# A change to a kernel

A Trainium2 kernel in raw Bass. Each change is traced through the code before it is run; then its result is given, and at the end why.

## The inputs

From the reference program:

~~~python
D_MODEL = 1024
BATCH = 1
SEQ = 256
DEPTH = 1
ATT_Q_HEADS = 8
ATT_KV_HEADS = 2
ATT_HEAD_DIM = 64
WINDOW = 128
ATT_BLOCK = 128
GLA_HEADS = 4
GLA_DK = 64
GLA_DV = 128
GLA_GATE_RANK = 16
GLA_GATE_NORMALIZER = 16.0
GLA_CHUNK = 64
N_EXPERTS = 32
TOP_K = 4
D_EXPERT = 1024
SWIGLU_LIMIT = 7.0
SWIGLU_ALPHA = 1.702
MOE_BLOCK = 128
NORM_EPS = 1e-6
ATT_WIDTH = ATT_Q_HEADS * ATT_HEAD_DIM
ATT_KV_WIDTH = ATT_KV_HEADS * ATT_HEAD_DIM
GLA_K_WIDTH = GLA_HEADS * GLA_DK
GLA_V_WIDTH = GLA_HEADS * GLA_DV
MIX_WIDTH = ATT_WIDTH + GLA_V_WIDTH
IN_SPLITS = (ATT_WIDTH, ATT_KV_WIDTH, ATT_KV_WIDTH, GLA_K_WIDTH, GLA_K_WIDTH, GLA_V_WIDTH, GLA_V_WIDTH, GLA_GATE_RANK)
IN_WIDTH = 2 * ATT_WIDTH + 2 * ATT_KV_WIDTH + 2 * GLA_K_WIDTH + 2 * GLA_V_WIDTH + GLA_GATE_RANK - ATT_WIDTH
D_FF = 2816
A_HEADS = 8
A_HEAD_DIM = 64
A_WIDTH = A_HEADS * A_HEAD_DIM
MOBA_BLOCK = 256
MOBA_TOPK = 3
Q_CHUNK = 64
G_GROUPS = 8
G_CHUNK = 128
G_WIDTH = 512
G_GROUP_DIM = G_WIDTH // G_GROUPS
def setup_inputs(seed=0):
    out = dict(first_inputs(seed))
    for name, value in second_inputs(seed + 1).items():
        if name != "x":
            out[name + "_2"] = value
    return out
def setup_inputs(seed=0):
    import zlib
    import numpy as np
    out = dict(_drawn_inputs(seed))
    spreads = {}
    factors = {'g_post_mix': 4.626,
     'g_post_ffn': 8.0,
     'g_gla_norm': 2.715,
     'sinks': 4.359,
     'b_router': 3.606,
     'b_mlp1': 7.807,
     'b_mlp2': 8.0,
     'ffn1_norm_2': 2.792,
     'mix_norm_2': 2.812,
     'gmlp_ln_g_2': 8.0,
     'gmlp_ln_b_2': 45.82,
     'gmlp_b_s_2': 3.798,
     'b_gate_2': 8.0,
     'ffn2_norm_2': 3.149}
    for name, (base, spread) in spreads.items():
        noise = np.random.default_rng([zlib.crc32(name.encode()), seed]).standard_normal(out[name].shape)
        drawn = base * np.exp(spread * noise) if base else spread * noise
        out[name] = __import__('jax').numpy.asarray(drawn.astype(out[name].dtype))
    for name, factor in factors.items():
        out[name] = (out[name] * factor).astype(out[name].dtype)
    return out
~~~

## The kernel

This version passes the check below. Parts that the changes do not touch are left out, as marked.

~~~python
from contextlib import ExitStack
import concourse.bass as bass
from concourse import mybir
F32 = mybir.dt.float32
F32R = mybir.dt.float32r
U32 = mybir.dt.uint32
I32 = mybir.dt.int32
ALU = mybir.AluOpType
ACT = mybir.ActivationFunctionType
AX = mybir.AxisListType
P = 128
S = 256
D = 1024
TT = S // P
# ... lines 15 to 22 left out
E, TOPK = 32, 4
CAP = 64
MAXB = S // CAP
MAXOVER = S * TOPK // CAP
# ... lines 27 to 33 left out
RAW, PAIRS = 4, 3
N_ADA = 6 * 4
N_MIX1 = N_ADA + 10 + 4
N_MOE = 6
C_MOE = N_MIX1
C_FFN1 = C_MOE + N_MOE * E
C_MIX2 = C_FFN1 + 3 * FB
C_FFN2 = C_MIX2 + 26
N_FFN = 3 * FB
def build(nc, a, out):
    ctx = ExitStack()
    with ctx:
        sb = lambda name, shape, dt=F32: ctx.enter_context(nc.sbuf_tensor(name, shape, dt))
# ... lines 47 to 57 left out
        gains = sb("gains", [P, 4, D])
# ... lines 59 to 64 left out
        before = sb("before", [P, P])
# ... lines 66 to 84 left out
        ring2 = sb("ring2", [P, RAW, 2048])
        w_hi, w_lo = sb("w_hi", [P, PAIRS, 2048], F32R), sb("w_lo", [P, PAIRS, 2048], F32R)
# ... lines 87 to 157 left out
        gt = (HT[:].rearrange("p k s -> p (k s)").rearrange("p (s t n) -> p s t n", s=2, t=TT),
              gains[:, 1:3, :].rearrange("p a (t n) -> p a t n", t=TT))
# ... lines 160 to 188 left out
        ys = gains[:, 0, 0:HALF]
# ... lines 190 to 196 left out
        weights_used = sem("weights_used")
        over_landed = [sem(f"over_landed{s}") for s in range(SLOTS)]
        over_used = sem("over_used")
        load_x, load_c, load_small = sem("load_x"), sem("load_c"), sem("load_small")
        load_gains2 = sem("load_gains2")
        load_bada2, load_gains1, load_gains3 = sem("load_bada2"), sem("load_gains1"), sem("load_gains3")
        load_moe, load_mix2, load_wr = sem("load_moe"), sem("load_mix2"), sem("load_wr")
# ... lines 204 to 213 left out
        mix_x, mix_h = sem("mix_x"), sem("mix_h")
# ... lines 215 to 237 left out
        row_ps, row_sg, row_fa, row_turn = sem("row_ps"), sem("row_sg"), sem("row_fa"), sem("row_turn")
# ... lines 239 to 246 left out
        landed2 = [sem(f"landed2_{s}") for s in range(RAW)]
        hi_ready = sem("hi_ready")
        lo_ready = sem("lo_ready")
# ... lines 250 to 252 left out
        m2_pe, m2_dve, m2_act, m2_pool = sem("m2_pe"), sem("m2_dve"), sem("m2_act"), sem("m2_pool")
# ... lines 254 to 273 left out
        over.used, over.landed, over.used0 = over_used, over_landed, SLOTS
# ... lines 275 to 277 left out
        def raw(n):
            if n < C_MOE:
                return ring1[:, n % RAW1, :]
            return ring2[:, (n - C_FFN1) % RAW, :]
        slot_k1 = lambda n: raw(n).rearrange("p (k n) -> p k n", k=1)
        slot_k2 = lambda n: raw(n).rearrange("p (k n) -> p k n", k=2)
        expert_slot = lambda j, k: ring[:, j, :].rearrange("p (k n) -> p k n", k=k)
        slot_k4 = lambda n: raw(n).rearrange("p (k n) -> p k n", k=4)
        slot_k8 = lambda n: raw(n).rearrange("p (k n) -> p k n", k=8)
        def landing(n):
            if n < C_MOE:
                return landed1[n % RAW1], 16 * (n // RAW1 + 1)
            return landed2[(n - C_FFN1) % RAW], 16 * ((n - C_FFN1) // RAW + 1)
# ... lines 291 to 332 left out
        def _(sp):
            def load(n, chunk):
                view, src = chunk
                if n >= C_FFN1:
                    sp.wait_ge(lo_ready, n - C_FFN1 + 1)
                elif n >= RAW1:
                    left(n - RAW1)
                sp.dma_start(view(n)[:, :, 0:src.shape[2]], src).then_inc(landing(n)[0], 16)
            def left(n):
                if n in SPLIT1:
                    sp.wait_ge(lo1_ready, SPLIT1.index(n) + 1)
                else:
                    sp.wait_ge(weights_used, used1(n))
# ... lines 346 to 354 left out
            for j in range(N_MOE):
# ... lines 356 to 358 left out
                if 2 * j + 1 >= RAW1:
                    sp.wait_ge(weights_used, C_MOE)
                sp.dma_start(*expert_chunk(0, j)).then_inc(landed[j], 16)
            with sp.Fori(0, E - 1) as i:
                for j in range(N_MOE):
                    sp.wait_ge(weights_used, i * N_MOE + (C_MOE + j + 1))
                    sp.dma_start(*expert_chunk(i + 1, j)).then_inc(landed[j], 16)
            sp.wait_ge(r_dve, R_LIST)
            n_over = sp.value_load(listi[0:1, 32:33], min_val=0, max_val=MAXOVER)
            sp.sem_inc(over_used, SLOTS)
            with sp.If(n_over > 0):
                with sp.Fori(0, n_over) as i:
                    e = sp.value_load(listi[0:1, bass.ds(i, 1)], min_val=0, max_val=E - 1)
                    for j in range(N_MOE):
                        sp.wait_ge(weights_used, C_FFN1 - N_MOE + j + 1)
                        sp.wait_ge(over_used, i * N_MOE + (j + 1))
                        sp.dma_start(*expert_chunk(e, j)).then_inc(over_landed[j], 16)
            def ffn(c0, wg, wu, wd):
                def put(n, dst, src, i):
                    need = n - C_FFN1 + 1
                    sp.wait_ge(lo_ready, need if i is None else i * (3 * FFN_UNROLL) + need)
                    sp.dma_start(dst(n), src).then_inc(landing(n)[0], 16)
                def gate_up(b, i=None):
                    at = b * 256 if i is None else i * (256 * FFN_UNROLL) + b * 256
                    put(gate_chunk(c0, b), slot_k8, kp(wg)[:, :, bass.ds(at, 256)], i)
                    put(up_chunk(c0, b), slot_k8, kp(wu)[:, :, bass.ds(at, 256)], i)
                def down(b, i=None):
                    at = b * 256 if i is None else i * (256 * FFN_UNROLL) + b * 256
                    put(down_chunk(c0, b), slot_k2, kp(wd[bass.ds(at, 256), :]), i)
                gate_up(0)
                gate_up(1)
                down(0)
                with sp.Fori(0, FFN_LOOPS) as i:
                    for b in FFN_LOOP:
                        gate_up(b, i)
                        down(b - 1, i)
                for b in FFN_TAIL:
                    gate_up(b)
                    down(b - 1)
                down(FB - 1)
            sp.wait_ge(over_used, n_over * N_MOE + RING_2)
            sp.wait_ge(weights_used, C_FFN1 - N_MOE + RING_2)
            sp.sem_inc(lo_ready, RAW)
            ffn(C_FFN1, a["ffn1_w_gate_2"][0], a["ffn1_w_up_2"][0], a["ffn1_w_down_2"][0])
            for n, c in enumerate(chunks_mix2()):
                load(C_MIX2 + n, c)
            ffn(C_FFN2, a["ffn2_w_gate_2"][0], a["ffn2_w_up_2"][0], a["ffn2_w_down_2"][0])
            for t in range(TT):
                for hf in range(2):
                    cols = slice(hf * HALF, (hf + 1) * HALF)
                    sp.wait_ge(out_ready, 2 * t + hf + 1)
                    sp.dma_start(out[0, t * P:(t + 1) * P, cols], H[:, t, cols]).then_inc(stored, 16)
            sp.wait_ge(stored, 16 * 2 * TT)
        @block.gpsimd
        def _(pool):
            steps = [0]
            def step(ins):
                ins.then_inc(consts, 1)
                steps[0] += 1
            def select(t, pattern, op, fill, base, cm):
                step(pool.affine_select(out=t, in_=t, compare_op=op, fill=fill, base=base,
                                        pattern=pattern, channel_multiplier=cm))
            row = lambda v: v.partition_broadcast(P)
            step(pool.memset(ident[:], 0.0))
            pool.wait_ge(consts, steps[0])
            select(ident[:], [[-1, P]], ALU.not_equal, 1.0, 0, 1)
            assert steps[0] == N_IDENT
            for m, v in ((causal0, 0.0), (window1, 0.0), (causal1, 0.0), (glamask, 1.0),
                         (before, 1.0), (restart, 1.0)):
                step(pool.memset(m[:], v))
            step(pool.iota(iota[:], [[1, S]], base=0, channel_multiplier=0, allow_small_or_imprecise_dtypes=True))
            step(pool.iota(jgrid[:], [[1, MAXOVER], [0, E]], base=0, channel_multiplier=0,
                           allow_small_or_imprecise_dtypes=True))
            pool.wait_ge(consts, steps[0])
            select(causal0[:], [[-1, P]], ALU.is_ge, NEG, 0, 1)
            select(window1[:], [[-1, S]], ALU.is_ge, NEG, P, 1)
            select(causal1[:], [[-1, S]], ALU.is_ge, NEG, P, 1)
            select(glamask[:], [[1, P]], ALU.is_ge, 0.0, 0, -1)
            select(before[:], [[1, P]], ALU.is_gt, 0.0, 0, -1)
            pool.wait_ge(consts, steps[0])
            select(window1[:], [[1, S]], ALU.is_gt, NEG, 0, -1)
            select(glamask[:, CH:P], [[0, CH]], ALU.is_ge, 0.0, -CH, 1)
            step(pool.memset(restart[:].rearrange("p (c j) -> p c j", j=CH)[:, :, 0:1], 0.0))
            assert steps[0] == N_CONST
            pool.wait_ge(weights_used, used1(in1("ada", 0, 4)))
            pool.dma_start(gb[:, 0:2], a["b_gla_gate"].rearrange("o (k p) -> p (o k)", p=P),
                           allow_slow_non_contiguous=True).then_inc(load_small, 16)
            pool.dma_start(ggn, row(a["g_gla_norm"][0])).then_inc(load_small, 16)
            pool.dma_start(vec[:, 136:144], row(a["sinks"][0])).then_inc(load_small, 16)
            pool.dma_start(brt, row(a["b_router"][0])).then_inc(load_small, 16)
            pool.dma_start(gup, a["w_gla_gate_up"][0]).then_inc(load_small, 16)
            pool.wait_ge(weights_used, used1(in1("gk")))
            for m in range(2, 6):
                pool.dma_start(mod[:, m, :], row(a["b_ada"][0, m * D:(m + 1) * D])).then_inc(load_bada2, 16)
            for m, g in ((1, "g_post_mix"), (2, "g_pre_ffn"), (3, "g_post_ffn")):
                pool.dma_start(gains[:, m, :], row(a[g][0])).then_inc(load_gains1, 16)
            pool.wait_ge(gla_pe, 6)
            pool.dma_start(wr, kp(a["w_router"][0])).then_inc(load_wr, 16)
            pool.wait_ge(ada_ps, N_ADA_PS)
            for g in range(4):
                pool.dma_start(b1[g * E:(g + 1) * E, :], a["b_mlp1"][0]).then_inc(load_moe, 16)
            pool.dma_start(b2, a["b_mlp2"][0]).then_inc(load_moe, 16)
            pool.wait_ge(mix_h, 2 * TT)
            for m, g in ((1, "ffn1_norm_2"), (2, "mix_norm_2")):
                pool.dma_start(gains[:, m, :], row(a[g][0])).then_inc(load_gains2, 16)
            pool.dma_start(wsr, a["gmlp_w_s_2"][0].rearrange("g i j -> i g j")).then_inc(load_mix2, 16)
            pool.dma_start(bgate, row(a["b_gate_2"][0])).then_inc(load_mix2, 16)
            pool.dma_start(lng, row(a["gmlp_ln_g_2"][0])).then_inc(load_mix2, 16)
            pool.dma_start(lnb, row(a["gmlp_ln_b_2"][0])).then_inc(load_mix2, 16)
            pool.dma_start(bsT, a["gmlp_b_s_2"][0].rearrange("g i -> i g"),
                           allow_slow_non_contiguous=True).then_inc(load_mix2, 16)
# ... lines 470 to 475 stand in the diff
                pool.dma_start(gains[:, m, :], row(src)).then_inc(load_gains3, 16)
        UNITS = [(0, 0, (0, 1, 2, 3)), (0, 1, (0, 1, 2, 3)),
                 (1, 0, (0, 1)), (1, 0, (2, 3)), (1, 1, (0, 1)), (1, 1, (2, 3))]
        NU = len(UNITS)
        SCB, TPB, OB = 4, 6, 2
        ATTN = [(qT, kT2, lambda b: b // 2, va, lambda b, par: (b // 2) * HD),
                (q2T, k2T, lambda b: b, v2, lambda b, par: (2 * b + par) * HD)]
        SCORES, PROBT = (sc, sc2), (PT, PT2)
        MASKS = ((causal0, window1), (causal0, causal1))
        @block.tensor
        def _(pe):
            def arrived(n):
                pe.wait_ge(*landing(n))
            def ada_part(i, ks, bank):
                for k in ks:
                    n = in1("ada", i, k)
                    arrived(n)
                    for g in range(4):
                        mm = pe.matmul(PS[32 * g:32 * g + 32, bank, :], cb[:, k, :], raw(n)[:, g * HALF:(g + 1) * HALF],
                                       start=(k == 0), stop=(k == KC - 1))
                    mm.then_inc(weights_used, 1)
            def ada_sum(m):
                pe.wait_ge(ada_sb, m // 2 + 1)
                if m > 2:
                    pe.wait_ge(ada_ev, 2 * (m - 2))
                for h in range(2):
                    g = 32 * (2 * (m % 2) + h)
                    pe.matmul(PS[:, 6 + h, :], ones[g:g + 1, :], apart[m // 2][g:g + 1, :],
                              start=True, stop=True).then_inc(ada_ps, 1)
            def keep_busy(n, bank):
                for _ in range(n):
                    pe.matmul(PS[:, bank, 0:P], ident[:], ones[:], start=True, stop=True)
# ... lines 508 to 518 left out
            def split(n, k, i=None):
# ... lines 520 to 523 left out
                else:
                    at = n - C_FFN1
                    need = RAW + at + 1
                    pe.wait_ge(lo_ready, need if i is None else i * (3 * FFN_UNROLL) + need)
                    pair = [w[:, at % PAIRS, :] for w in (w_hi, w_lo)]
# ... lines 529 to 743 left out
            def turn_mixed(t):
                for hf in range(2):
                    pe.wait_ge(mix_h, 2 * t + hf + 1)
# ... lines 747 to 863 left out
            pe.sem_inc(over.gather, 1)
            pe.sem_inc(over.xsps, 1)
            pe.wait_ge(r_dve, R_LIST)
            n_over = pe.value_load(listi[0:1, 32:33], min_val=0, max_val=MAXOVER)
            with pe.If(n_over > 0):
                with pe.Fori(0, n_over) as i:
                    expert_pass(over, i)
            pe.wait_ge(over.ys, n_over + 1)
# ... lines 872 to 874 left out
            def ffn(c0, f, stage, first_tile):
# ... lines 876 to 916 left out
                def first_block():
                    for t in range(TT):
                        if t:
                            turn_tile(stage, t)
                        for u, n in enumerate((gate_chunk(c0, 0), up_chunk(c0, 0))):
# ... lines 922 to 928 left out
                            mm.then_inc(weights_used if t else row_ps, 1)
# ... lines 930 to 953 left out
                first_tile()
                down_tile(FB - 1, 1, ms=(1,), last=True).then_inc(weights_used, 1)
            keep_busy(20, 7)
            for hf in range(2):
                pe.wait_ge(half_h, half_of(0, 0, hf))
                turn_half(0, hf)
                keep_busy(2 + 4 * hf, 7)
            ffn(C_FFN1, 0, 2, lambda: turn_tile(3, 0))
            for j in range(2):
                turned(3, 0, j)
                half_rows(C_MIX2 + j, j, 0, 0)
            turn_tile(3, 1)
            for j in range(2):
                turned(3, 1, j)
                half_rows(C_MIX2 + j, j, 1, 1).then_inc(weights_used, 1)
            for j in range(2):
                for t in range(TT):
                    mm = half_rows(C_MIX2 + 2 + j, j, t, 2 + t)
                mm.then_inc(weights_used, 1)
            for c in range(4):
                two_cols(C_MIX2 + 4 + c, 4 + c)
            pe.wait_ge(ev2_act, 2)
            for j in range(2):
                for t in range(TT):
                    mm = half_rows(C_MIX2 + 8 + j, j, t, t)
                mm.then_inc(weights_used, 1)
            pe.wait_ge(ev2_dve, 4)
            def gates(c):
                if c == 0:
                    pe.wait_ge(ev2_dve, 6)
                    pe.wait_ge(ev2_act, 4)
                elif c % 2 == 0:
                    pe.wait_ge(g2_dve, c // 2)
                gate_half(c)
            attention(1, gates)
            pe.wait_ge(m2_pool, 1)
            for g in range(GG):
                mm = pe.transpose(PS[:, 4 + g // 4, (g % 4) * P:(g % 4 + 1) * P], wsr[:, g, :], ident[:])
            mm.then_inc(m2_pe, 1)
            gates(6)
            gates(7)
            pe.wait_ge(m2_act, M2_WST)
            pe.wait_ge(m2_dve, M2_LN)
            for g in range(GG):
                mm = pe.matmul(PS[:, 6 + g // 4, (g % 4) * P:(g % 4 + 1) * P], wsT[:, g, :],
                               zv[:, :, g * HD:(g + 1) * HD], start=True, stop=True)
            mm.then_inc(m2_pe, 1)
            pe.wait_ge(g2_dve, 4)
            pe.wait_ge(s_olo, 4)
            att = (att_hi, att_lo)
            wide_tile(C_BR2, 0, 2, att, 0, 0)
            wide_tile(C_BR2, 0, 2, att, 1, 0).then_inc(weights_used, 1)
            wide_tile(C_BR2 + 1, 1, 2, att, 0, 0)
            pe.wait_ge(m2_dve, M2_GM)
            for k in range(4):
                for t in range(TT):
                    mm = pe.transpose(PS[:, 4 + k // 2, (k % 2) * S + t * P:(k % 2) * S + (t + 1) * P],
                                      gm[:, t, k * P:(k + 1) * P], ident[:])
            mm.then_inc(m2_pe, 1)
            wide_tile(C_BR2 + 1, 1, 2, att, 1, 0).then_inc(weights_used, 1)
            pe.wait_ge(m2_lo, 2)
            gated = (gm_hi, gm_lo)
            wide_tile(C_BR2 + 2, 0, 2, gated, 0, 4)
            wide_tile(C_BR2 + 3, 1, 2, gated, 0, 4).then_inc(tile_done, 1)
            wide_tile(C_BR2 + 2, 0, 2, gated, 1, 4).then_inc(weights_used, 1)
            wide_tile(C_BR2 + 3, 1, 2, gated, 1, 4, (0,))
            turn_tile(4, 0)
            wide_tile(C_BR2 + 3, 1, 2, gated, 1, 4, (1,)).then_inc(weights_used, 1)
            def merged(j, t, ks=range(2)):
                turned(4, t, j // 2)
                return wide_tile(C_OUT2 + j, j, 4, (HT_hi, HT_lo), t, 0, ks)
# ... lines 1025 to 1038 left out
        def _(act):
# ... lines 1040 to 1062 left out
            def high1(at):
                n = SPLIT1[at]
                act.wait_ge(*landing(n))
                if at >= PAIRS1:
                    act.wait_ge(weights_used, used1(SPLIT1[at - PAIRS1]))
                hi, value = w1_hi[:, at % PAIRS1, :], raw(n)
                if n == in1("ga"):
                    hi, value = [v.rearrange("p (k n) -> p k n", k=8)[:, :, 0:RANK] for v in (hi, value)]
                act.activation(hi, value, ACT.Copy).then_inc(hi1_ready, 1)
            def mixed_copy(t, hf):
                act.wait_ge(turn_ps, 4 + 2 * t + hf + 1)
                act.activation(HT[:, 4 * hf:4 * hf + 4, t * P:(t + 1) * P], bank4(4 + 2 * t + hf), ACT.Copy).then_inc(turn_act, 1)
# ... lines 1075 to 1089 left out
            def turned_split(stage, dst=HT_hi, tiles=range(TT)):
                for t in tiles:
                    for hf in range(2):
                        act.wait_ge(turn_ps, 4 * stage + 2 * t + hf + 1)
                        act.activation(dst[:, 4 * hf:4 * hf + 4, t * P:(t + 1) * P], bank4(4 + 2 * t + hf),
                                       ACT.Copy).then_inc(ht_hi, 1)
# ... lines 1096 to 1099 left out
            def attention(z, dst, fill):
# ... lines 1101 to 1110 left out
                def evac(u):
# ... lines 1112 to 1114 left out
                    act.activation(PROBT[z][:, u % 2, :], PS[:, TPB + u % 2, :], ACT.Copy).then_inc(s_tev[z], 1)
# ... lines 1116 to 1124 left out
                for b in range(2):
                    act.activation(dst[:, 2 * b:2 * b + 2, :], bank2(OB + b), ACT.Copy).then_inc(s_oev[z], 1)
            def ada(i):
                act.wait_ge(weights_used, used1(in1("ada", i, KC - 1)))
                act.activation(apart[i], PS[:, (0, 7, 1)[i], :], ACT.Copy).then_inc(ada_sb, 1)
# ... lines 1130 to 1142 left out
            for k in range(KC):
                act.wait_ge(v_ready, k + 1)
                act.activation(HT1_hi[:, k, :], vb[:, k, :], ACT.Copy).then_inc(ht_hi, 1)
# ... lines 1146 to 1167 left out
            for t in range(TT):
                act.activation(gv[:, t, :], PS[:, 4 + t, :], ACT.Copy).then_inc(ev1_act, 1)
            high1(7)
            act.wait_ge(gla_pe, 3)
            act.activation(k2t.rearrange("p t c -> p (t c)"), PS[:, 3, :], ACT.Copy).then_inc(gla_act, 1)
# ... lines 1173 to 1195 left out
            for b in range(2):
                act.activation(HT1_hi[:, 4 + 2 * b:6 + 2 * b, :], bank2(4 + b), ACT.Copy).then_inc(gla_act, 1)
# ... lines 1198 to 1215 left out
            for c in range(2):
                rows = slice(c * CAP, (c + 1) * CAP)
                act.activation(b1s[rows].rearrange("p h f -> p (h f)"), b1[rows].rearrange("p (f c) -> p c f", c=2)[:, c, :],
                               ACT.Copy).then_inc(bias_hi, 1)
# ... lines 1220 to 1224 left out
            def gathered(s, n):
                act.wait_ge(s.gather, n)
                act.activation(xs, PS[:, 7, :], ACT.Copy).then_inc(s.xs, 1)
            def turned_tokens(s, n):
                act.wait_ge(s.xsps, n)
                act.activation(xsT.rearrange("p q h n -> p (q h n)"), PS[:, 4, :], ACT.Copy).then_inc(s.xst, 1)
            def expert_pass(s, i):
                def sigmoid(h):
                    act.wait_ge(s.xg[h], i + 1)
                    act.activation(sg, xg, ACT.Sigmoid, scale=ALPHA).then_inc(s.sg[h], 1)
                def hidden(h, bank):
                    act.wait_ge(s.aps[h], i + 1)
                    act.activation(aT[:, h].rearrange("p a b -> p (a b)"), PS[:, bank, 0:256], ACT.Copy).then_inc(s.at[h], 1)
                sigmoid(0)
                gathered(s, i + 2)
                hidden(0, 6)
                sigmoid(1)
                hidden(1, 7)
                turned_tokens(s, i + 2)
                act.wait_ge(s.selps, i + 1)
                act.activation(selgT.rearrange("p a b -> p (a b)"), PS[:, 5, 0:S], ACT.Copy).then_inc(s.selt, 1)
                act.wait_ge(s.used, i * N_MOE + (s.used0 + N_MOE))
                act.activation(ys, PS[:, 6, :], ACT.Copy).then_inc(s.ys, 1)
            gathered(main, 1)
            turned_tokens(main, 1)
            act.wait_ge(r_pe, 3)
            act.activation(GT, PS[0:E, 3, 0:S], ACT.Copy).then_inc(r_act, 1)
            act.sem_inc(over.xs, 1)
            act.sem_inc(over.xst, 1)
            with act.Fori(0, E) as i:
                expert_pass(main, i)
            act.wait_ge(main.ys, E + 1)
            act.sem_inc(over.ys, 1)
            act.wait_ge(r_dve, R_LIST)
            n_over = act.value_load(listi[0:1, 32:33], min_val=0, max_val=MAXOVER)
            with act.If(n_over > 0):
# ... lines 1261 to 1266 stand in the diff
                    if hf:
                        act.wait_ge(mix_w, TT + t + 1)
                    act.activation(dump2[:, hf * HALF:(hf + 1) * HALF], PS[:, 2 * t + hf, :], ACT.Square, scale=D ** -0.5,
                                   accum_out=msq[:, t, hf:hf + 1]).then_inc(half_sq, 1)
                root(0, t)
            expert_squares(0)
            x_squares(1, 0)
            root(1, 0)
            expert_squares(1)
            turned_split(2, tiles=(0,))
            x_squares(1, 1)
            root(1, 1)
            warm(ACT.Silu)
            def high(n, i=None):
                at = n - C_FFN1
                act.wait_ge(landed2[at % RAW], 16 * (at // RAW + 1) + (0 if i is None else i * (16 * 3 * FFN_UNROLL // RAW)))
                if at >= PAIRS:
                    used = n - PAIRS + 1
                    act.wait_ge(weights_used, used if i is None else i * (3 * FFN_UNROLL) + used)
                act.activation(w_hi[:, at % PAIRS, :], raw(n), ACT.Copy).then_inc(hi_ready, 1)
            def ffn(c0, f):
                def silu(b, i=None):
                    need = (FB - 1) * f + b
                    act.wait_ge(ffn_gate, need if i is None else i * FFN_UNROLL + need)
                    act.activation(fs, fs, ACT.Silu).then_inc(ffn_sg, 1)
                def block_of(b, i=None):
                    for n in range(3):
                        high(c0 + 3 * b + n, i)
                    silu(b, i)
                def first_silu(t):
                    if t == 0:
                        act.wait_ge(row_ps, 2 * f + 2)
# ... lines 1299 to 1314 left out
            ffn(C_FFN1, 0)
# ... lines 1316 to 1345 left out
            for b in range(2):
                act.activation(wsT[:, 4 * b:4 * b + 4, :], bank4(4 + b), ACT.Copy).then_inc(m2_act, 1)
# ... lines 1348 to 1354 left out
            for b in range(2):
                act.activation(gm_hi[:, 2 * b:2 * b + 2, :], bank2(4 + b), ACT.Copy).then_inc(m2_act, 1)
# ... lines 1357 to 1378 left out
        def _(dve):
# ... lines 1380 to 1406 left out
            def weigh_expert_half(t, hf):
                return dve.tensor_tensor(hcol(H[:, t], hf), PS[:, 2 * t + hf, :], hcol(gains[:, 3], hf), ALU.mult)
# ... lines 1409 to 1416 left out
            def turned_split(stage, hi=HT_hi, lo=HT_lo, tiles=range(TT)):
                for t in tiles:
                    for hf in range(2):
                        part = lambda T: T[:, 4 * hf:4 * hf + 4, t * P:(t + 1) * P]
                        dve.wait_ge(ht_hi, splits_before(stage) + 2 * t + hf + 1)
                        dve.tensor_tensor(part(lo), bank4(4 + 2 * t + hf), part(hi).bitcast(F32),
                                          ALU.subtract).then_inc(ht_lo, 1)
            def low1(at):
                dve.wait_ge(hi1_ready, at + 1)
                hi, lo, value = w1_hi[:, at % PAIRS1, :], w1_lo[:, at % PAIRS1, :], raw(SPLIT1[at])
                if SPLIT1[at] == in1("ga"):
                    hi, lo, value = [v.rearrange("p (k n) -> p k n", k=8)[:, :, 0:RANK] for v in (hi, lo, value)]
                dve.tensor_tensor(lo, value, hi.bitcast(F32), ALU.subtract).then_inc(lo1_ready, 1)
            def attention_low(z, hi, lo):
                for b in range(2):
                    dve.wait_ge(s_oev[z], b + 1)
                    rows = slice(2 * b, 2 * b + 2)
                    dve.tensor_tensor(lo[:, rows, :], bank2(OB + b), hi[:, rows, :].bitcast(F32),
                                      ALU.subtract).then_inc(s_olo, 1)
# ... lines 1436 to 1440 left out
            def attention(z, fill, early=lambda u: None, first=lambda u: None):
                def masked(u):
# ... lines 1443 to 1453 left out
                    if z == 0:
                        snk = sinkb[:, blks[0]:blks[0] + nh, par]
                        link(dve.tensor_tensor(mx, mx, snk, ALU.max))
                        dve.tensor_tensor(sink, snk, mx, ALU.subtract)
# ... lines 1458 to 1498 left out
            def low_token(k):
                dve.wait_ge(ht_hi, k + 1)
                dve.tensor_tensor(HT1_lo[:, k, :], vb[:, k, :], HT1_hi[:, k, :].bitcast(F32), ALU.subtract).then_inc(ht_lo, 1)
# ... lines 1502 to 1526 left out
            link(dve.tensor_tensor(flat(tmp), flat(bc), flat(tmp), ALU.subtract))
            link(dve.tensor_tensor_scan(flat(bc), restart[:], flat(tmp), 0.0, ALU.mult, ALU.add))
            part = lambda j: bc[:, :, :, j:j + 1].to_broadcast([P, 2, NCH, CH])
            dve.tensor_tensor(tmp, bc, part(CH // 2 - 1), ALU.subtract).then_inc(gla_dve, 1)
# ... lines 1531 to 1535 left out
            dve.tensor_tensor(tmp, part(CH - 1), bc, ALU.subtract).then_inc(gla_dve, 1)
# ... lines 1537 to 1596 left out
            for b in range(2):
                dve.wait_ge(gla_act, A_MIXT - 1 + b)
                rows = slice(4 + 2 * b, 6 + 2 * b)
                dve.tensor_tensor(HT1_lo[:, rows, :], bank2(4 + b), HT1_hi[:, rows, :].bitcast(F32),
                                  ALU.subtract).then_inc(mix_lo, 1)
# ... lines 1602 to 1607 left out
            dve.tensor_tensor(gains[:, 1, :], gains[:, 1, :], mod[:, 2, :], ALU.mult)
# ... lines 1609 to 1614 left out
            link(dve.scalar_tensor_tensor(out=gains[:, 2, :], in0=mod[:, 4, :], scalar=1.0, in1=gains[:, 2, :],
# ... lines 1616 to 1619 left out
            link(dve.tensor_tensor(gains[:, 3, :], gains[:, 3, :], mod[:, 5, :], ALU.mult))
            def mixed_mean(t):
                dve.tensor_scalar(ss[:, t:t + 1], msq[:, t, 0:1], msq[:, t, 1:2], EPS, ALU.add, ALU.add).then_inc(var_ready, 1)
            def weigh_mixed(t):
                weigh = lambda hf: dve.tensor_tensor(hcol(H[:, t], hf), PS[:, 2 * t + hf, :], hcol(gains[:, 1], hf), ALU.mult)
# ... lines 1625 to 1633 left out
            def add_mixed(t):
# ... lines 1635 to 1638 left out
                for hf in range(2):
                    dve.wait_ge(mix_x, 2 * t + hf + 1)
                    dve.tensor_tensor(hcol(H[:, t], hf), hcol(X[:, t], hf), hcol(gains[:, 2], hf), ALU.mult)
# ... lines 1642 to 1644 left out
            def shift_mixed(t):
                for hf in range(2):
                    h = hcol(H[:, t], hf)
                    dve.scalar_tensor_tensor(out=h, in0=h, scalar=ss[:, t:t + 1], in1=hcol(mod[:, 3], hf),
                                             op0=ALU.mult, op1=ALU.add).then_inc(mix_h, 1)
# ... lines 1650 to 1683 left out
            for c in range(2):
# ... lines 1685 to 1687 left out
                dve.tensor_tensor(low_rows, b1[rows].rearrange("p (f c) -> p c f", c=2)[:, c, :], low_rows.bitcast(F32),
                                  ALU.subtract).then_inc(bias_lo, 1)
            dve.sem_inc(main.ys, 1)
# ... lines 1691 to 1704 left out
            row = lambda v: v[0:1]
            link(dve.tensor_scalar(row(nb), row(cnt), float(CAP), None, ALU.is_gt))
            for b in range(2, MAXB):
                link(dve.scalar_tensor_tensor(out=row(nb), in0=row(cnt), scalar=float(b * CAP), in1=row(nb),
                                              op0=ALU.is_gt, op1=ALU.add))
            link(dve.tensor_tensor_scan(row(cum), row(ones[:])[:, 0:E], row(nb), 0.0, ALU.mult, ALU.add))
            over_e = lambda v: row(v).unsqueeze(1).to_broadcast([1, MAXOVER, E])
# ... lines 1712 to 1715 left out
            link(dve.scalar_tensor_tensor(out=listf[:, MAXOVER:2 * MAXOVER], in0=jgrid3[:, :, 0], scalar=1.0,
                                          in1=listf[:, MAXOVER:2 * MAXOVER], op0=ALU.add, op1=ALU.subtract))
            link(dve.tensor_scalar(listf[:, MAXOVER:2 * MAXOVER], listf[:, MAXOVER:2 * MAXOVER], float(CAP), float(S - CAP),
                                   ALU.mult, ALU.min))
            link(dve.tensor_copy(listf[:, 32:33], row(cum)[:, E - 1:E]))
# ... lines 1721 to 1729 left out
            def expert_pass(s, i, e, first, next_e, next_first):
                dve.wait_ge(s.used, i * N_MOE + (s.used0 + 1))
                weigh(e, iota[:, first])
                select(next_e, iota[:, next_first]).then_inc(s.sel, 1)
                dve.wait_ge(s.used, i * N_MOE + (s.used0 + 4))
                for h in range(2):
                    u = PS[:, 4 + h, :]
                    dve.tensor_scalar(xg, u[0:CAP], LIMIT, None, ALU.min).then_inc(s.xg[h], 1)
                    dve.tensor_scalar(xl, u[CAP:2 * CAP], LIMIT, -LIMIT, ALU.min, ALU.max).then_inc(s.dve, 1)
                    dve.wait_ge(s.dve, i * 4 + 2 * h + 1)
                    dve.wait_ge(s.xg[h], i + 1)
                    dve.scalar_tensor_tensor(out=xl, in0=xl, scalar=1.0, in1=xg, op0=ALU.add, op1=ALU.mult).then_inc(s.dve, 1)
                    dve.wait_ge(s.dve, i * 4 + 2 * h + 2)
                    dve.wait_ge(s.sg[h], i + 1)
                    dve.tensor_tensor(aa[:, h, :], xl, sg, ALU.mult).then_inc(s.a[h], 1)
                    dve.wait_ge(s.a[h], i + 1)
            dve.wait_ge(r_dve, R_LIST)
            dve.sem_inc(over.sel, 1)
            def listed(i, last):
                e = dve.value_load(listi[0:1, bass.ds(i, 1)], min_val=0, max_val=last)
                first = dve.value_load(listi[0:1, bass.ds(i + MAXOVER, 1)], min_val=0, max_val=S - CAP)
                return e, bass.ds(first, CAP)
            with dve.Fori(0, E - 1) as i:
                expert_pass(main, i, i, slice(0, CAP), i + 1, slice(0, CAP))
            expert_pass(main, E - 1, E - 1, slice(0, CAP), *listed(0, E))
            n_over = dve.value_load(listi[0:1, 32:33], min_val=0, max_val=MAXOVER)
            with dve.If(n_over > 0):
                with dve.Fori(0, n_over) as i:
                    expert_pass(over, i, *listed(i, E - 1), *listed(i + 1, E))
            def low(n, i=None):
                at = n - C_FFN1
                dve.wait_ge(hi_ready, at + 1 if i is None else i * (3 * FFN_UNROLL) + (at + 1))
                dve.tensor_tensor(w_lo[:, at % PAIRS, :], raw(n), w_hi[:, at % PAIRS, :].bitcast(F32),
                                  ALU.subtract).then_inc(lo_ready, 1)
            def low_part(n, part):
                at, cols = n - C_FFN1, slice(part * D, (part + 1) * D)
                dve.wait_ge(hi_ready, at + 1)
                ins = dve.tensor_tensor(w_lo[:, at % PAIRS, cols], raw(n)[:, cols], w_hi[:, at % PAIRS, cols].bitcast(F32),
# ... lines 1768 to 1779 stand in the diff
                    hi, lo = [v[:, b % 2].rearrange("p a b -> p (a b)") for v in (fa_hi, fa_lo)]
                    done = (FB - 1) * f + b - 1
                    dve.wait_ge(weights_used, plus(up_chunk(c0, b) + 1, 3 * FFN_UNROLL))
                    both(fa, 6).then_inc(ffn_step, 1)
                    dve.wait_ge(ffn_sg, plus(done + 1, FFN_UNROLL))
                    dve.wait_ge(ffn_step, plus(3 * done + 1, 3 * FFN_UNROLL))
                    dve.tensor_tensor(fa, fa, fs, ALU.mult).then_inc(ffn_step, 1)
                    dve.wait_ge(ffn_step, plus(3 * done + 2, 3 * FFN_UNROLL))
                    dve.tensor_copy(hi, fa).then_inc(ffn_step, 1)
                    dve.wait_ge(ffn_step, plus(3 * done + 3, 3 * FFN_UNROLL))
                    dve.tensor_tensor(lo, fa, hi.bitcast(F32), ALU.subtract).then_inc(ffn_a, 1)
                def both(dst, bank):
                    return dve.tensor_reduce(dst.rearrange("p (m s) -> p m s", m=2),
                                             PS[:, bank:bank + 2, :].rearrange("p m (v s) -> p m s v", v=2), AX.X, ALU.add)
                def gate_sum(b, i=None):
                    used = gate_chunk(c0, b) + 1
                    dve.wait_ge(weights_used, used if i is None else i * (3 * FFN_UNROLL) + used)
                    both(fs, 4).then_inc(ffn_gate, 1)
                def block_of(b, i=None):
                    for n in range(2):
                        low(c0 + 3 * b + n, i)
                    gate_sum(b, i)
                    low(c0 + 3 * b + 2, i)
                    hidden(b, i)
                def first_product(t):
                    cols = slice(t * S, (t + 1) * S)
                    dve.wait_ge(row_sg, TT * f + t + 1)
                    dve.tensor_tensor(fa[:, cols], fs[:, cols], PS[:, t, S:2 * S], ALU.mult).then_inc(row_fa, 1)
                def first_split(t):
                    src = PS[:, 2 + t, 0:S].rearrange("p (m n) -> p m n", m=2)
                    hi, lo = [v[:, 0, :, t * P:(t + 1) * P] for v in (fa_hi, fa_lo)]
# ... lines 1811 to 1816 stand in the diff
                first_product(1)
                low(c0 + 4)
                first_split(0)
                first_split(1).then_inc(ffn_a, 1)
                gate_sum(1)
                low(c0 + 5)
                hidden(1)
                with dve.Fori(0, FFN_LOOPS) as i:
                    for b in FFN_LOOP:
                        block_of(b, i)
                for b in FFN_TAIL:
                    block_of(b)
            dve.wait_ge(acc_done, 1)
            weigh_expert_half(0, 1).then_inc(mix_w, 1)
            dve.wait_ge(half_sq, 1)
            weigh_expert_half(0, 0)
            mean(0, 0, 2)
            inverse(0, 0)
            add_expert_half(0, 0)
            add_expert_half(0, 1)
            dve.wait_ge(acc_done, 2)
            weigh_expert_half(1, 1).then_inc(mix_w, 1)
            mean(1, 0, 4)
            inverse(1, 0)
            dve.wait_ge(load_gains2, 2 * 16)
            scaled(0, gains[:, 1], half_h)
            dve.wait_ge(half_sq, 5)
            weigh_expert_half(1, 0)
            mean(0, 1, 6)
            inverse(0, 1)
            add_expert_half(1, 0)
            add_expert_half(1, 1)
            turned_split(2, tiles=(0,))
            mean(1, 1, 8)
            inverse(1, 1)
            scaled(1, gains[:, 1], half_h)
            turned_split(2, tiles=(1,))
            ffn(C_FFN1, 0)
            low(C_MIX2)
            dve.wait_ge(tile_done, 1)
            add(0, 0.5)
            mean(2, 0)
            inverse(2, 0)
            scaled(0, gains[:, 2], half_h)
            turned_split(3, tiles=(0,))
            dve.wait_ge(weights_used, C_FFN1 + N_FFN)
            add(1, 0.5)
            low(C_MIX2 + 1)
            mean(2, 1)
            inverse(2, 1)
            scaled(1, gains[:, 2], half_h)
            turned_split(3, tiles=(1,))
            for c in range(2, 7):
                low(C_MIX2 + c)
            for c, dst in enumerate((q2T, q2T, k2T, k2T)):
                dve.wait_ge(weights_used, C_MIX2 + 5 + c)
                dve.tensor_copy(dst[:, 2 * (c % 2):2 * (c % 2) + 2, :], bank2(4 + c)).then_inc(ev2_dve, 1)
                low(C_MIX2 + 7 + c)
            low(C_MIX2 + 11)
            dve.wait_ge(weights_used, C_MIX2 + 10)
            for t in range(TT):
                dve.tensor_copy(v2[:, t, :], PS[:, t, :]).then_inc(ev2_dve, 1)
            def gate(s):
                dve.wait_ge(weights_used, C_GATE2 + 2 * s + 2)
                b = bgate[:, s * HALF:(s + 1) * HALF].unsqueeze(1).to_broadcast([P, TT, HALF])
                dve.tensor_tensor(gt[s // 2][:, s % 2], PS[:, 0:2, :], b, ALU.add).then_inc(g2_dve, 1)
            dve.wait_ge(load_mix2, 5 * 16)
            attention(1, lambda u: low(C_GATE2 + 2 + u), lambda u: gate(u // 2) if u % 2 else None)
            attention_low(1, att_hi, att_lo)
            low(C_BR2)
            dve.wait_ge(ev2_act, 4)
            for t in range(TT):
                ins = dve.bn_stats(lnv[:, t, 0:6], zv[:, t, :])
            link(ins)
            for t in range(TT):
                ins = dve.bn_aggr(lnv[:, t, 6:8], lnv[:, t, 0:6])
            link(ins)
            dve.tensor_scalar(lnv[:, :, 7], lnv[:, :, 7], EPS, None, ALU.add).then_inc(m2_dve, 1)
            dve.wait_ge(m2_act, 1)
            link(dve.reciprocal(lnv[:, :, 7], lnv[:, :, 7]))
            for t in range(TT):
                link(dve.tensor_scalar(zv[:, t, :], zv[:, t, :], lnv[:, t, 6:7], lnv[:, t, 7:8], ALU.subtract, ALU.mult))
            for v, op in ((lng, ALU.mult), (lnb, ALU.add)):
                ins = dve.tensor_tensor(zv, zv, v.unsqueeze(1).to_broadcast([P, TT, GW]), op)
                if v is lng:
                    link(ins)
            ins.then_inc(m2_dve, 1)
            gate(3)
            low(C_BR2 + 1)
            dve.wait_ge(m2_pe, 2)
            for g in range(GG):
                src = PS[:, 6 + g // 4, (g % 4) * P:(g % 4 + 1) * P].rearrange("p (t d) -> p t d", t=TT)
                cols = slice(g * HD, (g + 1) * HD)
                ins = dve.scalar_tensor_tensor(out=gm[:, :, cols], in0=src, scalar=bsT[:, g:g + 1], in1=zu[:, :, cols],
                                               op0=ALU.add, op1=ALU.mult)
            ins.then_inc(m2_dve, 1)
            low(C_BR2 + 2)
            for b in range(2):
                dve.wait_ge(m2_act, M2_GMT - 1 + b)
                dve.tensor_tensor(gm_lo[:, 2 * b:2 * b + 2, :], bank2(4 + b), gm_hi[:, 2 * b:2 * b + 2, :].bitcast(F32),
                                  ALU.subtract).then_inc(m2_lo, 1)
# ... lines 1918 to 1921 left out
            low(C_BR2 + 3)
# ... lines 1923 to 1931 left out
            low(C_OUT2)
# ... lines 1933 to 1936 left out
            low(C_OUT2 + 1)
# ... lines 1938 to 1941 left out
            low(C_OUT2 + 3)
# ... lines 1943 to 1948 left out
            scaled(0, gains[:, 3], half_h)
# ... lines 1950 to 1953 left out
            low(C_FFN2 + 1)
            mean(3, 1)
            inverse(3, 1)
            scaled(1, gains[:, 3], half_h)
            turned_split(5, tiles=(1,))
            ffn(C_FFN2, 1)
            for t in range(TT):
# ... lines 1961 to 1967 left out
                scaled(t, gains[:, 0], out_ready)
# ... lines 1969 to 1981 left out
_INS = ["x", "c", "w_ada", "b_ada", "g_pre_mix", "g_post_mix", "g_pre_ffn", "g_post_ffn", "w_in", "w_gla_gate_up",
        "b_gla_gate", "g_gla_norm", "sinks", "w_out", "w_router", "b_router", "w_mlp1", "b_mlp1", "w_mlp2", "b_mlp2",
        "ffn1_norm_2", "ffn1_w_gate_2", "ffn1_w_up_2", "ffn1_w_down_2", "mix_norm_2", "w_in_2", "gmlp_ln_g_2",
# ... lines 1985 to 2000 left out
~~~

## The check

Each version is built for the chip and then run in the instruction-level simulator with its race detector on. The run must end, and the outputs must be finite and agree with the reference within bounds. A version can fail by a data race, a semaphore race, a deadlock, NaN or inf, wrong values, a read of memory that it has not written, or a refusal by the build. The simulator fills memory that was never written with NaN and refuses most reads of bytes that still belong to an earlier tile.

## Change 1, to the kernel above

~~~diff
--- before.py
+++ after.py
@@ -470,6 +470,8 @@
             pool.wait_ge(load_mix2, 5 * 16)
             pool.affine_select(out=wsr, in_=wsr, compare_op=ALU.is_ge, fill=0.0, base=0,
                                pattern=[[0, GG], [-1, P]], channel_multiplier=1).then_inc(m2_pool, 1)
+            pool.wait_ge(hi_ready, 2)
+            pool.tensor_tensor(w_lo[:, 1, :], raw(C_FFN1 + 1), w_hi[:, 1, :].bitcast(F32), ALU.subtract).then_inc(lo_ready, 1)
             pool.wait_ge(half_x, 2 * 2 * TT)
             for m, g in ((3, "ffn2_norm_2"), (0, "final_norm_2")):
                 src = a[g][0] if m == 3 else a[g]
@@ -1261,6 +1263,11 @@
                 with act.Fori(0, n_over) as i:
                     expert_pass(over, i)
             warm(ACT.Sqrt)
+            act.wait_ge(over_used, n_over * N_MOE + 5)
+            act.wait_ge(weights_used, C_FFN1 - N_MOE + 5)
+            act.wait_ge(*landing(C_FFN1 + 1))
+            act.wait_ge(hi_ready, 1)
+            act.activation(w_hi[:, 1, :], raw(C_FFN1 + 1), ACT.Copy).then_inc(hi_ready, 1)
             def expert_squares(t):
                 act.wait_ge(acc_done, t + 1)
                 for hf in range(2):
@@ -1768,12 +1775,11 @@
                                         ALU.subtract)
                 if part:
                     ins.then_inc(lo_ready, 1)
-            for n in range(C_FFN1, C_FFN1 + 2):
-                dve.wait_ge(weights_used, C_FFN1 - N_MOE + 4 + (n - C_FFN1))
-                dve.wait_ge(over_used, n_over * N_MOE + (4 + n - C_FFN1))
-                dve.wait_ge(*landing(n))
-                dve.tensor_copy(w_hi[:, n - C_FFN1, :], raw(n)).then_inc(hi_ready, 1)
-                low(n)
+            dve.wait_ge(weights_used, C_FFN1 - N_MOE + 4)
+            dve.wait_ge(over_used, n_over * N_MOE + 4)
+            dve.wait_ge(*landing(C_FFN1))
+            dve.tensor_copy(w_hi[:, 0, :], raw(C_FFN1)).then_inc(hi_ready, 1)
+            low(C_FFN1)
             def ffn(c0, f):
                 def hidden(b, i=None):
                     plus = lambda n, k: n if i is None else i * k + n
@@ -1811,6 +1817,8 @@
                     dve.wait_ge(row_turn, TT * f + t + 1)
                     link(dve.tensor_copy(hi, src))
                     return dve.tensor_tensor(lo, src, hi.bitcast(F32), ALU.subtract)
+                if f == 0:
+                    dve.wait_ge(lo_ready, RAW + 2)
                 low(c0 + 2)
                 first_product(0)
                 low(c0 + 3)
~~~

### Trace

1. The hunks, in order.
   - Pool hunk: after the `wsr` select it adds `pool.wait_ge(hi_ready, 2)` and a subtract that reads `raw(C_FFN1 + 1)` (ring2 slot 1) and `w_hi[:, 1, :]`, writes `w_lo[:, 1, :]` and increments `lo_ready`.
   - Act hunk: after `warm(ACT.Sqrt)` it adds waits on `over_used`, `weights_used`, landing of chunk C_FFN1+1 and `hi_ready` 1. It then copies into `w_hi[:, 1, :]` and increments `hi_ready`.
   - Dve hunk: the two-trip loop becomes one trip for C_FFN1 only.
   - Dve ffn hunk: for f == 0 it adds `dve.wait_ge(lo_ready, RAW + 2)` before `low(c0 + 2)`.

2. Operands of the Pool subtract. `raw(C_FFN1 + 1)` is `ring2[:, 1, :]`, [P, 2048] F32. `w_hi[:, 1, :]` is bitcast to F32 and the output is F32R of the same shape. All three are in SBUF, so the rule that GpSimd has no PSUM access is not touched. The DVE form being replaced had the same operands and types, and elementwise work on this engine is slower but available.

3. Do the bytes that Pool and Act touch exist before the first read? Ring2 slot 1 is filled by the `put` of n = C_FFN1+1 on `landed2[1]`, value 16; Act waits `landing(C_FFN1 + 1)`, which is (landed2[1], 16). `w_hi[:, 1, :]` is written by Act, and Pool waits `hi_ready` 2. The second increment can only be Act's: DVE's is the first, and Act waits for 1 before its copy. Later increments by `high(c0+2)` follow on Act in program order. These reads are covered.

4. Which waits went with the removed trip n = C_FFN1+1? Besides the `hi_ready` wait inside `low(n)`, they were `weights_used` C_FFN1 - N_MOE + 5, `over_used` n_over*N_MOE + 5, and the landing. Act now has all three with the same numbers, and `n_over` is loaded on Act before the `If`. Pool inherits them through `hi_ready` 2. Whether the split buffers share bytes with the expert ring is in lines left out, but the moved writes keep the same guards.

5. Can the new chain hang? SP passes `lo_ready` needs 1 to 4 after `sp.sem_inc(lo_ready, RAW)`, so chunks 0 to 3 load. DVE copies chunk 0, `hi_ready` = 1, and runs `low(C_FFN1)`. Act copies chunk 1, `hi_ready` = 2. Pool subtracts, and `lo_ready` reaches 4+1+1 = 6. DVE's new wait for RAW+2 = 6 is then met. Pool's earlier waits (`mix_h`, `load_mix2`) belong to earlier phases, and its `half_x` wait comes after the subtract. Act's copy stands before `expert_squares`, and its inputs do not need those squares. No cycle appears.

6. Is `hi_ready` well ordered as a semaphore? Its increments are DVE, then Act's copy after the wait for 1, then Act's `high(c0+2)` onward on the same in-order engine. `low(C_FFN1)` waits for 1, which only the DVE copy can supply first. That one is sound.

7. Is `lo_ready` equally ordered? Its values after the 4 from SP come from two engines. DVE's `low(C_FFN1)` waits `hi_ready` ≥ 1, then subtracts and increments. Pool waits `hi_ready` ≥ 2. That value needs DVE's `tensor_copy` and Act's copy, but neither follows DVE's `low`. The copy's increment releases both sides: DVE into `low(C_FFN1)`, and Act into its copy and then Pool. Pool's other waits before the subtract, such as `mix_h` and `load_mix2`, concern earlier phases. Nothing printed makes Pool's increment come after the increment of `low(C_FFN1)`.

8. The consumers of value 5. On PE, `split` for at = 0 has `need = RAW + at + 1` = 5 and `pe.wait_ge(lo_ready, need)`, after which it uses `w_lo[:, 0, :]`. That 5 is meant to be DVE's increment. If Pool finishes first, 4+1 = 5 is reached with `w_lo[:, 0, :]` unfinished. On SP, the fifth `put`, down(0), has n - C_FFN1 + 1 = 5 and loads into ring2 slot (4 % 4) = 0, the slot `low(C_FFN1)` is still reading. SP's wait accepts either increment; PE's stands behind its `half_h` waits, which DVE raises only after `low(C_FFN1)`.

9. Does the added DVE wait close this? `dve.wait_ge(lo_ready, RAW + 2)` holds later DVE increments (7 onward) behind Pool's, so value 6 means both are done and every value above 6 is by DVE alone. PE's wait for at = 1, need 6, requires both increments and is safe. The wait comes after both increments have been issued, so it says nothing about which of them makes 5.

10. Would timing hide it? By the Trainium skill's rates, a 2048-element fp32 DVE `tensor_tensor` takes about 2.3 µs, an Act copy of that length near 1.9 µs, and a GpSimd two-input add about 4.5 µs. DVE would normally increment first, so numbers would probably come out right. Timing is not an ordering, though; the same skill states that the engines run in parallel and synchronise only through semaphores. A detector working from order alone sees two unordered increments below a wait.

11. Remaining place: slot 1 reuse. SP's put of n = C_FFN1+5 into ring2 slot 1 needs `lo_ready` 6, which includes Pool's increment, and that increment follows Act's read of the slot. Landed2[1] reaches 32 only after that, so Act's wait for 16 is unambiguous.

12. Weighing. Operands, landings and the chain of waits hold, and no hang is seen. The fault is `lo_ready` = 5, which either DVE's `low(C_FFN1)` or Pool's subtract may supply while SP waits for it. The data hazard on ring2 slot 0 follows from that ambiguous wait and needs the less likely order, whereas the unordered increments are there on every schedule. The forecast is a semaphore race.

Verdict before the run: it fails with a semaphore race (chance of passing: 8 in 100).

### Result

The version failed with a semaphore race.

~~~text
SemaphoreRace: Pool (I-644) increments semaphore 205:lo_ready from 5 to 6 and is not ordered after SP (I-304)'s wait for it >= 5, which can be met by DVE (I-6003) (incremented it to 5) and also by this update: on hardware the wait may pass after either.
~~~

## Trying a fix

Steps 7 and 8 found this fault: semaphore 205:lo_ready stands at 4 from SP, SP (I-304) waits for 5, and Pool (I-644), recorded as 5 to 6, is not ordered after DVE (I-6003). Pool can wait for RAW + 1 before its subtract.

~~~diff
--- before.py
+++ after.py
@@ -472,4 +472,5 @@
                                pattern=[[0, GG], [-1, P]], channel_multiplier=1).then_inc(m2_pool, 1)
             pool.wait_ge(hi_ready, 2)
+            pool.wait_ge(lo_ready, RAW + 1)
             pool.tensor_tensor(w_lo[:, 1, :], raw(C_FFN1 + 1), w_hi[:, 1, :].bitcast(F32), ALU.subtract).then_inc(lo_ready, 1)
             pool.wait_ge(half_x, 2 * 2 * TT)
~~~

Only SP's 4 and the DVE increment can satisfy Pool's new wait for 5, since later DVE increments stand behind the wait for 6. Pool's increment is then ordered after every increment counted by a wait for 5, on SP and on PE. DVE reaches `low(C_FFN1)` without needing the Pool subtract, so no cycle appears. A byte overlap in left-out lines or Pool's float32r result could still hide a second fault, but the moved guards match the old ones, so a pass is likely. Chance of passing: 90 in 100.

The patched version passed the check.

The pass confirms that the chain of waits closes and that no second fault in the check was hidden behind the first; the patched version was not run on a chip. The patch cures the fault. Pool's subtract now starts only after `low(C_FFN1)`, so the overlap of those two subtracts is given up, while Act's copy may still overlap `low(C_FFN1)`. The moved work stays on Act and Pool, and no other printed place needs the same mend.

## Why change 1 failed

The message reports a breach of this rule: a wait for a count must not be open to an increment that is ordered neither after the wait nor after the increments that the wait counted. Before the change both `low(n)` calls ran on DVE, and their program order protected the waits in `put` and `split`.

On a chip, Pool finishing first would let SP overwrite slot 0 before `low(C_FFN1)` ends. The skill's engine rates make that order unlikely, so actual harm stays unclear (not run).

The trace in hindsight. The forecast was right. Steps 7 and 8 decided it, and step 9's conclusion stands: the wait for `RAW + 2` does not settle which engine supplies the fifth count.

The numbers recount: RAW + 2 = 6, 4 % 4 = 0, and step 10's 2.3, 1.9 and 4.5 µs. Step 8's naming of `down(0)` as the fifth chunk rests on a left-out definition, though the message's wait fits. Step 5's chain is borne out by the patched version, which ran to its end with DVE's wait for 6 in place. The data hazard of step 12 is gone in the patched version.

To carry over. When one step of a counted stream moves to another engine, check whether both engines now increment the same semaphore, and whether any wait between the two values can be met by either. A later wait on the total does not order them.
